# A change to a kernel

A Trainium2 kernel in raw Bass. Each change is traced through the code before it is run; then its result is given, and at the end why.

## The inputs

From the reference program:

~~~python
D_MODEL = 1024
BATCH = 1
SEQ = 128
DEPTH = 1
DEC_BATCH = 1
DEC_SEQ = 1024
PAST_LEN = 256
GRID_W = 64
GLA_HEADS = 4
GLA_DV = (D_MODEL // 2) // GLA_HEADS
GLA_DK = GLA_DV // 2
GLA_GATE_RANK = 16
GLA_GATE_NORM = 16.0
GLA_CHUNK = 64
HEAD_DIM = 64
ATT_HEADS = (D_MODEL // 2) // HEAD_DIM
KV_HEADS = ATT_HEADS // 4
Q_BLOCK = 128
ROPE_THETA = 10000.0
ROPE_AXIS_PAIRS = HEAD_DIM // 4
N_EXPERTS = 32
TOP_K = 4
EXPERT_FF = D_MODEL
SWIGLU_LIMIT = 7.0
SWIGLU_ALPHA = 1.702
RMS_EPS = 1e-6
SPLIT_SIZES = (GLA_HEADS * GLA_DK, GLA_HEADS * GLA_DK, GLA_HEADS * GLA_DV, GLA_HEADS * GLA_DV,
               GLA_GATE_RANK, GLA_GATE_RANK,
               ATT_HEADS * HEAD_DIM, KV_HEADS * HEAD_DIM, KV_HEADS * HEAD_DIM)
D_IN = sum(SPLIT_SIZES)
D_MIX = GLA_HEADS * GLA_DV + ATT_HEADS * HEAD_DIM
kernel_name = "hybrid_gla_gqa_moe_diffusion_step"
~~~

The reference program's inputs, by name, type and shape:

~~~text
x_prompt: float32 [1, 128, 1024]
x_sample: float32 [1, 1024, 1024]
c: float32 [1, 1024]
cache_k: float32 [1, 1, 256, 2, 64]
cache_v: float32 [1, 1, 256, 2, 64]
state_gla_fwd: float32 [1, 1, 4, 64, 128]
state_gla_bwd: float32 [1, 1, 4, 64, 128]
c_ctx: float32 [1024]
w_ada: float32 [1, 1024, 6144]
b_ada: float32 [1, 6144]
norm_mix: float32 [1, 1024]
w_in: float32 [1, 1024, 2336]
w_gate_f: float32 [1, 16, 256]
b_gate_f: float32 [1, 256]
w_gate_b: float32 [1, 16, 256]
b_gate_b: float32 [1, 256]
gla_norm: float32 [1, 128]
q_norm: float32 [1, 64]
k_norm: float32 [1, 64]
w_out: float32 [1, 1024, 1024]
norm_ffn: float32 [1, 1024]
w_router: float32 [1, 1024, 32]
b_router: float32 [1, 32]
w_gu: float32 [1, 32, 1024, 2048]
b_gu: float32 [1, 32, 2048]
w_down: float32 [1, 32, 1024, 1024]
b_down: float32 [1, 32, 1024]
final_norm: float32 [1024]
~~~

## The kernel

This version passes the check below. Parts that the changes do not touch are left out, as marked.

~~~python
import math
import itertools
import concourse.bass as bass
from concourse import mybir
from contextlib import ExitStack, contextmanager
P = 128
class Chain:
    def __init__(self, eng, sem):
        self.eng, self.sem, self.base, self.n = eng, sem, 0, 0
    def start(self, base=0):
        self.base, self.n = base, 0
    def link(self, ins):
        ins.then_inc(self.sem, 1)
        self.n += 1
        self.eng.wait_ge(self.sem, self.base + self.n)
def trunk_kernel(nc, t_in, t_out):
# ... lines 17 to 22 left out
    NT = NS + 1
    TOK = NT * P
# ... lines 25 to 30 left out
    NE = t_in["w_router"].shape[2]
    TOPK = 4
    FF = t_in["w_down"].shape[2]
    EPS = 1e-6
    H = 512
    KEYS = (NS + NC) * P
    C_LR, C_QB, C_KB = 1536, 1568, 2080
    LISTW = TOK
    PADS = P
    UNIT = 64
# ... lines 41 to 43 left out
    MAX_UNITS = TOK * TOPK // UNIT + NE
# ... lines 45 to 47 left out
    x1_d = hid("x_after_mixing", (TOK, DM))
    h2_d = hid("expert_inputs", ((TOK + PADS) * 2, DM), BF)
    moe_d = hid("expert_sums", (TOK + PADS, DM))
# ... lines 51 to 62 left out
    with ctx:
        W = 53200
        AR = ctx.enter_context(nc.sbuf_tensor("arena", [P, W], F32))
        PS = ctx.enter_context(nc.psum_tensor("psum", [P, 8 * H], F32))
        sems, past, stages = {}, [], [0]
        def sem(name):
            if name not in sems:
                sems[name] = nc.alloc_semaphore(name=f"{name}_{stages[0]}")
            return sems[name]
# ... lines 72 to 75 left out
        def stage(keep, clear_own=False):
            with nc.Block() as block:
                yield block
            held_on = "ident_in listed_out0 listed_out1 listed_in gathered added_up".split()
# ... lines 80 to 91 left out
        def ar(at, n, rows=P, r0=0):
            assert at + n <= W
            return AR[r0:r0 + rows, at:at + n]
        def r3(ap, a):
            return ap.rearrange("p (a b) -> p a b", a=a)
        qkT = r3(ar(0, 4 * TOK), 4)
        v_all = r3(ar(4608, NT * H), NT)
        ga_all = r3(ar(9216, NT * H), NT)
        qaT = r3(ar(13824, 4 * TOK), 4)
        kaT = ar(18432, TOK + NC * P)
        va = r3(ar(19840, (NT + NC) * P), NT + NC)
        lrT = ar(21248, TOK, 2 * RANK)
        w_in = r3(ar(22400, KT * DIN), KT)
# ... lines 105 to 127 left out
        def kept(n, rows=P):
            to[0] += n
            return ar(to[0] - n, n, rows)
        ident = kept(P)
        identb = kept(P // 2).bitcast(BF)
        pickrow = kept(4 * UNIT // 2).bitcast(BF)
        RING_A = [r3(ar(4608 + 4096 * i, 4096), KT) for i in range(4)]
        crow = ar(0, P, 2 * KT)
        scT = kept(2 * KT)
# ... lines 137 to 144 left out
        kf = r3(ar(22400, NT * H), NT)
        UX = ar(27008, NT * H).rearrange("p (g u c) -> p g u c", g=NT, u=4)
        ag = [ar(27008 + H * g, H) for g in (0, 1, 8, 2, 7, 3, 6, 4, 5)]
        S0 = r3(ar(31616, H), 4)
        RING_B = [r3(ar(32128 + 4096 * i, 4096), KT) for i in range(2)]
# ... lines 150 to 158 left out
        Sc = [r3(ar(49024 + H * i, H), 4) for i in range(2)]
# ... lines 160 to 162 left out
        oattT = r3(ar(36224, 4 * TOK), 4)
# ... lines 164 to 169 left out
        kc = r3(ar(51460, NC * P), NC)
        w_out = r3(ar(27008, KT * DM), KT)
# ... lines 172 to 174 left out
        x1 = ar(43520, DM)
        h2 = ar(44544, DM)
        mixT = [ar(45568, DM), ar(49984, DM)]
        h2T = ar(46592, DM)
        junkE = ar(47616, H).bitcast(mybir.dt.bfloat16)
# ... lines 180 to 187 stand in the diff
        w_lo = [[ar(slot(p, c), 1024).bitcast(BF) for c in range(CHUNKS)] for p in range(2)]
        w_hi = [[ar(slot(p, c - 2) + 1024, 1024).bitcast(BF) for c in range(CHUNKS)] for p in range(2)]
        xg, xT = ar(0, H).bitcast(BF), ar(H, H).bitcast(BF)
        gsig, uact = ar(2 * H, H), ar(3 * H, H)
        aT = ar(4 * H, H).bitcast(BF)
# ... lines 193 to 203 left out
        lrT1 = ar(21248, TOK, LR1)
        negh = kept(10)
        ss, msq, rstd = kept(1), kept(1), kept(1)
# ... lines 207 to 214 left out
        ent = sm(4 * TOPK).bitcast(I32)
        entries_of = [ent, ar(51360, 4 * TOPK).bitcast(I32)]
        slots_of = [sloti, ar(51376, TOPK).bitcast(I32)]
        logit, brt, picked, pickedsum, place, expert, spare = (sm(NE) for _ in range(7))
        tokid = kept(2 * NT + 1)
        padid = tokid[:, 2 * NT:2 * NT + 1]
        cnti, ntl, tstartf = sm(NE).bitcast(I32), sm(NE), sm(NE)
        tstart = kept(NE + 1).bitcast(I32)
        tlast = kept(NE).bitcast(I32)
        listed, held, moved = kept(2).bitcast(I32), kept(2 * DELAY + 2), kept(2 * DELAY)
        present = kept(2).bitcast(I32)
        assert to[0] <= W
        def bank(b, n=H, off=0):
            return PS[:, b * H + off:b * H + off + n]
        def bc(ap, n):
            p_, a_ = ap.shape
            return ap.unsqueeze(2).broadcast_to([p_, a_, n])
        def wait(eng, sem_, value):
            eng.wait_ge(sem_, value)
            if not isinstance(value, int):
                eng.wait_ge(sem("ident_in"), 16)
        def settle(eng, steps):
            eng.sem_inc(sem(steps), 1)
        ADA1 = (2, 3, 0, 1)
        W_PIECES = ((C_LR, 32 + H), (C_KB, 2 * P), (0, H), (512, H), (1024, H))
        with stage("pads_out gate_w_in") as block:
            def tiles(eng, body):
                body(0, 0, 1, False)
                with eng.Fori(0, NS // 2) as i:
# ... lines 244 to 246 left out
            def _(sp):
                sp.dma_start(crow[0:KT, :], t_in["c"][0].rearrange("(j p) -> j p", p=P)).then_inc(sem("cond_in"), 16)
                sp.dma_start(crow[KT:2 * KT, :], t_in["c_ctx"].rearrange("(j p) -> j p", p=P)).then_inc(sem("cond_in"), 16)
                sp.dma_start(ident, t_in["ident"]).then_inc(sem("ident_in"), 16)
# ... lines 251 to 271 left out
                with sp.Fori(0, NS // 2 - 1) as i:
# ... lines 273 to 278 left out
            def _(act):
# ... lines 280 to 294 left out
                act.dma_start(tokid, t_in["tokid"]).then_inc(sem("norms_in"), 16)
                act.dma_start(expert, spread(t_in["expert_id"])).then_inc(sem("norms_in"), 16)
# ... lines 297 to 303 left out
                def body(g, b, n, latent):
                    nb, nn = 1 - b, (n if b == 0 else n + 1)
                    wait(act, sem(f"x_in{nb}"), nn * 16)
                    wait(act, sem("x_normed"), g + 1)
                    nc.scalar.activation(xjunk, xs[nb], ACT.Square, accum_out=ss).then_inc(sem("x_squared"), 1)
                    wait(act, sem("proj_qb"), g + 1)
                    wait(act, sem("rotated"), g)
                    nc.scalar.activation(sq[:, 0:H], bank(2), ACT.Square).then_inc(sem("qb_squared"), 1)
                    wait(act, sem("proj_kv"), g + 1)
                    wait(act, sem("lr_transposed"), g)
                    nc.scalar.activation(lrs, bank(3, 32), ACT.Copy).then_inc(sem("lr_staged"), 1)
                    nc.scalar.activation(va[:, ds(g, 1), :], bank(3, P, 32 + P).unsqueeze(1), ACT.Copy).then_inc(sem("va_kept"), 1)
                    nc.scalar.activation(sq[:, H:H + P], bank(3, P, 32), ACT.Square).then_inc(sem("kb_squared"), 1)
                    wait(act, sem("x_transposed"), g + 2)
                    wait(act, sem("proj_ga"), g)
                    nc.scalar.activation(hT[nb], PS[:, 0:DM], ACT.Copy).then_inc(sem("hT_ready"), 1)
                    wait(act, sem("proj_qk"), g + 1)
                    wait(act, sem("qk_transposed"), g)
                    nc.scalar.activation(qks, bank(4), ACT.Copy).then_inc(sem("qk_staged"), 1)
                    wait(act, sem("qk_transposed"), g + 1)
                    nc.scalar.activation(qkT[:, :, ds(g * P, P)], r3(bank(7), 4), ACT.Copy).then_inc(sem("qkT_kept"), 1)
                    wait(act, sem("proj_ga"), g + 1)
                    wait(act, sem("ga_kept"), g)
                    nc.scalar.activation(sg, bank(6), ACT.Sigmoid).then_inc(sem("ga_sig"), 1)
                    wait(act, sem("lr_transposed"), g + 1)
                    nc.scalar.activation(kaT[:, ds(g * P, P)], bank(7, P), ACT.Copy)
                    nc.scalar.activation(lrT[:, ds(g * P, P)], PS[0:32, 7 * H + P:7 * H + 2 * P], ACT.Copy).then_inc(sem("lrT_kept"), 1)
                act.wait_ge(sem("x_transposed"), 1)
                nc.scalar.activation(hT[0], PS[:, 0:DM], ACT.Copy).then_inc(sem("hT_ready"), 1)
                tiles(act, body)
            @block.gpsimd
            def _(pool):
# ... lines 336 to 341 left out
                nc.gpsimd.tensor_copy(identb, ident).then_inc(sem("const_set"), 1)
# ... lines 343 to 354 left out
                def body(g, b, n, latent):
                    norm_x(g + 2)
                    wait(pool, sem("qk_mean"), g + 1)
                    nc.gpsimd.tensor_tensor(rq, vq, negh, ALU.pow).then_inc(sem("qk_rstd"), 1)
                    wait(pool, sem("qk_scaled"), g + 1)
                    wait(pool, sem("rotated"), g)
                    for lo, m, half in ((0, NH, 0), (H, NKV, 1)):
                        nc.gpsimd.tensor_tensor(r3(qw[:, lo:lo + m * HD], m), r3(qn[:, lo:lo + m * HD], m),
                                                nw[:, half * HD:half * HD + HD].unsqueeze(1).broadcast_to([P, m, HD]),
                                                ALU.mult).then_inc(sem("qk_weighted"), 1)
                    if latent:
                        wait(pool, sem("qk_weighted"), g * 2 + 2)
                        wait(pool, sem(f"rope_in{b}"), (n if b else n - 1) * 16)
                        S2 = rope[b][:, HD:2 * HD]
                        pairs = lambda ap, o: ap.rearrange("p (h c two) -> p h c two", h=NH + NKV, two=2)[:, :, :, o]
                        for o in range(2):
                            nc.gpsimd.tensor_tensor(pairs(qn, o), pairs(qw, 1 - o),
                                                    S2.rearrange("p (c two) -> p c two", two=2)[:, :, o].unsqueeze(1)
                                                    .broadcast_to([P, NH + NKV, HD // 2]),
                                                    ALU.mult).then_inc(sem("swapped"), 1)
                    wait(pool, sem("ga_kept"), g + 1)
                    gg = ga_all[:, ds(g, 1), :].rearrange("p a (h c) -> p (a h) c", h=GH)
                    nc.gpsimd.tensor_tensor(gg, gg, gn.unsqueeze(1).broadcast_to([P, GH, DV]), ALU.mult).then_inc(sem("ga_done"), 1)
                tiles(pool, body)
            @block.vector
            def _(dve):
# ... lines 381 to 389 left out
                def part_keep(i):
                    dve.wait_ge(sem("ada1_parted"), i + 1)
                    nc.vector.tensor_tensor(parts1[i], bank(4 + i % 2), bias1[:, ADA1[i] * H:(ADA1[i] + 1) * H], ALU.add).then_inc(sem("part1_kept"), 1)
                def scale_keep(i):
                    for k, mods in enumerate((mAc, mA)):
                        at = slice((ADA1[i] - 2) * H, (ADA1[i] - 1) * H)
                        dve.wait_ge(sem("mod1_summed"), 2 * i + k + 1)
                        nc.vector.scalar_tensor_tensor(mods[0][:, at], bank(6 + k), 1.0, nrow[:, at], ALU.add, ALU.mult).then_inc(sem("scale_kept"), 1)
# ... lines 398 to 404 left out
                def norm_x(g, slot, nload, mods):
                    wait(dve, sem("x_squared"), g + 1)
                    nc.vector.tensor_scalar(msq, ss, 1.0 / DM, EPS, ALU.mult, ALU.add).then_inc(sem("x_mean"), 1)
                    wait(dve, sem("x_rstd"), g + 1)
                    own.link(nc.vector.scalar_tensor_tensor(xs[slot], xs[slot], rstd, mods[0], ALU.mult, ALU.mult))
                    if isinstance(g, int):
                        dve.wait_ge(sem("shift_kept"), 3 + g)
                    nc.vector.tensor_tensor(xs[slot], xs[slot], mods[1], ALU.add).then_inc(sem("x_normed"), 1)
# ... lines 413 to 415 left out
                def body(g, b, n, latent):
# ... lines 417 to 419 left out
                    own.link(nc.vector.tensor_reduce(ssq, r3(sq, NH + NKV), AX.X, ALU.add))
                    nc.vector.tensor_scalar(vq, ssq, 1.0 / HD, EPS, ALU.mult, ALU.add).then_inc(sem("qk_mean"), 1)
                    wait(dve, sem("qk_rstd"), g + 1)
                    nc.vector.tensor_tensor(r3(qn[:, 0:H], NH), r3(bank(2), NH), bc(rq[:, 0:NH], HD), ALU.mult).then_inc(sem("q_scaled"), 1)
                    nc.vector.tensor_tensor(r3(qn[:, H:H + P], NKV), r3(bank(3, P, 32), NKV), bc(rq[:, NH:NH + NKV], HD),
                                            ALU.mult).then_inc(sem("qk_scaled"), 1)
                    if latent:
# ... lines 427 to 429 left out
                        own.link(nc.vector.tensor_tensor(r3(sq, NH + NKV), r3(qw, NH + NKV),
# ... lines 431 to 434 left out
                        nc.vector.tensor_tensor(by_head(qr, "r v"), by_head(sq, "v r"), by_head(qn, "v r"), ALU.add)
                        nc.vector.tensor_tensor(qr[:, H:H + P], sq[:, H:H + P], qn[:, H:H + P], ALU.add).then_inc(sem("rotated"), 1)
# ... lines 437 to 443 left out
                    nc.vector.tensor_copy(qaT[:, :, ds(g * P, P)], r3(bank(2), 4)).then_inc(sem("qaT_kept"), 1)
# ... lines 445 to 448 left out
            def _(pe):
                def x_transpose(g, slot):
                    wait(pe, sem("x_normed"), g + 1)
                    wait(pe, sem("hT_ready"), g)
                    for j in range(KT):
                        last = nc.tensor.transpose(PS[:, j * P:(j + 1) * P], xs[slot][:, j * P:(j + 1) * P], ident)
# ... lines 455 to 463 left out
                nc.tensor.transpose(bank(7, 2 * KT), crow, ident[0:2 * KT, 0:2 * KT]).then_inc(sem("condT_made"), 1)
# ... lines 465 to 488 left out
                def body(g, b, n, latent):
# ... lines 490 to 520 left out
                    nc.tensor.transpose(PS[0:32, 7 * H + P:7 * H + 2 * P], lrs, ident).then_inc(sem("lr_transposed"), 1)
# ... lines 522 to 533 left out
        with stage("pads_out cache_in") as block:
# ... lines 535 to 681 left out
            def _(dve):
# ... lines 683 to 709 left out
                def add(i):
# ... lines 711 to 724 left out
                def ada_scaled(n):
# ... lines 726 to 728 left out
                    nc.vector.scalar_tensor_tensor(mrow2[n % 2], bank(7)[0:2, :], 1.0, nrow2, ALU.add, ALU.mult).then_inc(sem("mod2_ready"), 1)
# ... lines 730 to 736 left out
                def mean(s):
                    dve.wait_ge(sem("o_squared"), s + 1)
                    nc.vector.tensor_scalar(vo4, so4, 1.0 / DV, EPS * HD, ALU.mult, ALU.add).then_inc(sem("o_mean"), 1)
# ... lines 740 to 885 left out
        with stage("pads_out mE_in w_out_in", clear_own=True) as block:
# ... lines 887 to 915 left out
            def _(pool):
# ... lines 917 to 923 left out
                for k, n in enumerate((2 * FF, FF)):
                    pool.wait_ge(sem("braw_in"), 16 * k + 16)
                    if k == 0:
                        nc.gpsimd.tensor_scalar(braw[:, FF:2 * FF], braw[:, FF:2 * FF], 1.0, None, ALU.add).then_inc(sem("up_bias_raised"), 1)
# ... lines 928 to 940 left out
            def _(act):
# ... lines 942 to 950 left out
                nc.scalar.activation(kaT[:, TOK:TOK + NC * P], bank(O_BANK, NC * P), ACT.Copy).then_inc(sem("kcT_kept"), 1)
# ... lines 952 to 954 left out
                nc.scalar.activation(pT[1][:, 0:NH * P], PS[:, T_BANKS[0] * H:(T_BANKS[0] + 2) * H], ACT.Copy).then_inc(sem("c_pT"), 1)
# ... lines 956 to 975 left out
            def _(dve):
# ... lines 977 to 983 left out
                def peaks(n, r):
# ... lines 985 to 988 left out
                    nc.vector.tensor_reduce(mx2[:, 0:1], PS[:, KEYS:3 * H], AX.X, ALU.max).then_inc(sem("shared_bank_read"), 1)
# ... lines 990 to 995 left out
                def close(g, mixed):
                    wait(dve, sem("mixed"), mixed)
                    wait(dve, sem("share_kept"), g + 1)
                    nc.vector.tensor_tensor(oattT[:, :, ds(g * P, P)], r3(bank(O_BANK), RG), r3(share, RG), ALU.mult).then_inc(sem("norm_done"), 1)
# ... lines 1000 to 1005 left out
                nc.vector.tensor_tensor(oattT[:, :, 0:P], r3(bank(O_BANK), RG), r3(share, RG), ALU.mult).then_inc(sem("norm_done"), 1)
                def cycle(t, r):
# ... lines 1008 to 1017 left out
                    if turns_on(t, r):
# ... lines 1019 to 1023 left out
                        nc.vector.tensor_copy(to, r3(bank(t_bank(r - 1, 4)), NKV)).then_inc(sem("pT_kept4"), 1)
# ... lines 1025 to 1028 left out
            def _(pe):
# ... lines 1030 to 1033 left out
                for hh in range(NH):
                    v, r = hh // RG, hh % RG
                    last = nc.tensor.matmul(PS[:, T_BANKS[0] * H + hh * P:T_BANKS[0] * H + (hh + 1) * P], qaT[heads_rows(v), r, 0:P],
                                            kaT[heads_rows(v), 0:P], start=True, stop=True)
                last.then_inc(sem("c_scored"), 1)
                def score(n, r):
                    wait(pe, sem("q_staged"), n + 1)
                    for v, lo, hi_ in ((0, 0, H), (1, 0, H // 2), (1, H // 2, H // 2 + H), (0, H, 2 * H), (1, H // 2 + H, KEYS), (0, 2 * H, KEYS)):
                        if (v, lo) == (0, 2 * H):
                            wait(pe, sem("shared_bank_scored"), n + 1)
                        ins = nc.tensor.matmul(PS[:, v * KEYS + lo:v * KEYS + hi_], qst[heads_rows(v), r * P:(r + 1) * P],
# ... lines 1045 to 1049 left out
                def spread_shares(shares):
                    for r in range(RG):
                        for v in range(NKV):
                            at = v * RG + r
                            last = nc.tensor.matmul(bank(T_BANKS[0])[heads_rows(v), r * P:(r + 1) * P],
                                                    shares[:, at:at + 1].broadcast_to([P, HD]), ident, start=True, stop=True)
# ... lines 1056 to 1059 left out
                for hh in range(NH):
                    last = nc.tensor.transpose(PS[:, T_BANKS[0] * H + hh * P:T_BANKS[0] * H + (hh + 1) * P], pr[1][:, hh * P:(hh + 1) * P], ident)
# ... lines 1062 to 1068 left out
                def cycle(t, r):
                    n = t * RG + r
                    m, q = n - 1, (r - 2) % RG
                    def turn(i):
# ... lines 1073 to 1075 left out
                        for at, (v, k) in enumerate(blocks):
                            last = nc.tensor.transpose(bank(t_bank(r - 1, i), P, at * P),
                                                       pr[(r - 1) % 2][:, v * KEYS + k * P:v * KEYS + (k + 1) * P], ident)
# ... lines 1079 to 1088 left out
                    early = isinstance(t, int) and t == 0 and r == 1
# ... lines 1090 to 1126 left out
        def raw_chunk(p, c):
            return r3(raw[p][c], 2)
        def arrived(p, c):
            return f"w_{('even', 'odd')[p]}{c}"
        LATE = NT - 1
        def latent_tiles(eng, body):
            body(1)
            with eng.Fori(0, (NT - 3) // 2) as i:
                body(i * 2 + 2, 0)
                body(i * 2 + 3, 1)
            body(LATE)
        def bound(eng, e):
            return eng.value_load(tstart[0:1, ds(e, 1)], min_val=0, max_val=MAX_UNITS)
        def last_unit(eng, e):
            return eng.value_load(tlast[0:1, ds(e, 1)], min_val=0, max_val=MAX_UNITS)
        def experts(eng, expert):
            expert(0, 0)
            with eng.Fori(0, (NE - 2) // 2) as i:
                expert(i * 2 + 1, 1)
                expert(i * 2 + 2, 0)
            expert(NE - 1, 1)
        def final(e):
            return isinstance(e, int) and e == NE - 1
        def expert_units(eng, body):
            def expert(e, p):
                s = 0 if isinstance(e, int) and e == 0 else bound(eng, e)
                n = bound(eng, e + 1)
                body(e, p, s, True)
                with eng.If_lt(eng.to_reg(s + 1), n):
                    with eng.Fori(s + 1, n) as j:
                        body(e, p, j, False)
            experts(eng, expert)
        def expert_units_dividing(eng, body):
            def between(e, p, s1, last):
                with eng.If_lt(eng.to_reg(s1), last):
                    with eng.Fori(s1, last) as j:
                        body(e, p, j, False, None)
            def expert(e, p):
                s = 0 if isinstance(e, int) and e == 0 else bound(eng, e)
# ... lines 1166 to 1169 left out
                last = last_unit(eng, e)
                with eng.If_lt(eng.to_reg(s), last):
# ... lines 1172 to 1174 left out
                with eng.If_lt(eng.to_reg(last), s + 1):
                    body(e, p, s, True, s + 1)
            experts(eng, expert)
# ... lines 1178 to 1187 left out
        opening = lambda j: isinstance(j, int)
# ... lines 1189 to 1191 left out
        def high(e, p, c):
            if isinstance(e, int) and e == 0 and c == 1:
                return ar(slot(1, CHUNKS - 2), 1024).bitcast(BF)
            return w_hi[p][c]
        with stage("") as block:
            @block.sync
            def _(sp):
                def load(e, p, c):
                    sp.dma_start(raw_chunk(p, c), chunk_src(e, c)).then_inc(sem(arrived(p, c)), 16)
                def tile(g, x_src):
                    wait(sp, sem("x1_made"), g)
                    sp.dma_start(xr, x_src).then_inc(sem("xr_in"), 16)
                    if isinstance(g, int) and g == 0:
# ... lines 1205 to 1209 left out
                    if isinstance(g, int) and g == LATE:
# ... lines 1211 to 1216 left out
                with sp.Fori(1, LATE) as g:
                    tile(g, x_lat[ds(g * P - P, P), :])
                tile(LATE, x_lat[(LATE - 1) * P:LATE * P, :])
# ... lines 1220 to 1230 left out
                sp.wait_ge(sem("first_listed"), 2)
                sp.wait_ge(sem("tiles_known"), 2)
                sp.wait_ge(sem("listed_out0"), 16 * TOPK * (NT + 1) // 2)
                sp.wait_ge(sem("listed_out1"), 16 * TOPK * (NT // 2))
# ... lines 1235 to 1243 left out
                def reload(e, p):
                    past, present = bound(sp, e - 1), bound(sp, e)
# ... lines 1246 to 1248 left out
                    for c in range(CHUNKS - 2, CHUNKS):
                        wait(sp, sem(f"used{c - 10}"), present)
                        load(e, p, c)
                with sp.Fori(0, (NE - 2) // 2) as i:
# ... lines 1253 to 1270 left out
            def _(pool):
                pool.wait_ge(sem("pads_out"), 16)
                def stage_mix(g, b):
                    wait(pool, sem("mix_transposed"), g)
                    nc.gpsimd.tensor_copy(mixs, ga_all[:, ds(g, 1), :].rearrange("p o c -> p (o c)")).then_inc(sem("mix_staged"), 1)
                    if not isinstance(g, int) or g >= 2:
                        wait(pool, sem("projected"), g - 1)
                    nc.gpsimd.tensor_copy(r3(mixT[b][:, H:2 * H], 4), oattT[:, :, ds(g * P, P)]).then_inc(sem("attT_made"), 1)
# ... lines 1279 to 1281 left out
                def scatter(b, odd):
                    wait(pool, sem("entries_made"), b + 1)
                    settle(pool, "pool_steps")
                    for k in range(TOPK):
# ... lines 1286 to 1291 left out
                pool.sem_inc(sem("x_turned"), 1)
# ... lines 1293 to 1296 left out
                def body(g, b=None):
                    b = g % 2 if b is None else b
                    if not isinstance(g, int) or g < LATE:
                        stage_mix(g + 1, 1 - b)
                    if not isinstance(g, int) or g >= 2:
                        scatter(g - 2, b)
                    norm(g)
                latent_tiles(pool, body)
                def gather(j):
                    wait(pool, sem("x_turned"), j + 1)
                    settle(pool, "pool_steps")
                    pool.indirect_dma_start(out=xg, out_offset=None, in_=h2_d,
                                            in_offset=bass.IndirectOffsetOnAxis(ap=present.bitcast(U32)[:, 0:1], axis=0)).then_inc(sem("gathered"), 16)
                scatter(LATE - 1, 1 - LATE % 2)
                pool.wait_ge(sem("h2_made"), NT)
                nc.gpsimd.memset(yo, 0.0).then_inc(sem("y_made"), DELAY)
                pool.wait_ge(sem("h2_out"), 16 * NT)
# ... lines 1314 to 1320 stand in the diff
                    nc.gpsimd.tensor_copy(moved, held[:, 0:2 * DELAY]).then_inc(sem("moved_made"), 1)
                    wait(pool, sem("moved_made"), j + 1)
                    settle(pool, "pool_steps")
                    if fresh:
                        nc.gpsimd.tensor_copy(held[:, 0:2], present.bitcast(F32)).then_inc(sem("taken"), 1)
                    else:
                        pool.sem_inc(sem("taken"), 1)
                    nc.gpsimd.tensor_copy(held[:, 2:2 * DELAY + 2], moved).then_inc(sem("taken"), 1)
                def add_up(j):
                    wait(pool, sem("taken"), j * 2 + 2)
                    wait(pool, sem("y_made"), j + 1)
                    settle(pool, "pool_steps")
                    pool.indirect_dma_start(out=moe_halves,
                                            out_offset=bass.IndirectOffsetOnAxis(ap=held.bitcast(U32)[:, 2 * DELAY:2 * DELAY + 1], axis=0),
                                            in_=yo, in_offset=None, compute_op=ALU.add).then_inc(sem("added_up"), 16)
                def fetch(e, at):
                    row = nc.s_assert_within(e * LISTW + at * UNIT, 0, (NE - 1) * LISTW + TOK - UNIT,
                                             skip_runtime_bounds_check_because="an expert has at most TOK rows, in TOK / 64 units")
                    pairs = list_d[ds(row, UNIT), :].rearrange("t (h w) -> t h w", h=2)
                    for h in range(2):
                        pool.dma_start(listed[group(h), :], pairs[:, h, :]).then_inc(sem("listed_in"), 16)
                def body(j, following):
                    if following is not None:
                        fetch(*following)
# ... lines 1345 to 1367 stand in the diff
                wait(pool, sem("gathered"), T * 16)
                gather(T)
                for i in range(DELAY):
                    shift(T + i, False)
                    add_up(T + i)
                wait(pool, sem("added_up"), T * 16 + 16 * DELAY)
                wait(pool, sem("gathered"), T * 16 + 16)
                pool.sem_inc(sem("all_added"), 1)
# ... lines 1376 to 1379 left out
            def _(act):
                def turned_mix(g, b):
                    wait(act, sem("mix_transposed"), g + 1)
                    if not isinstance(g, int) or g >= 2:
# ... lines 1384 to 1393 left out
                def turned_h2(b):
                    wait(act, sem("h2_transposed"), b + 1)
                    wait(act, sem("routed"), b)
                    nc.scalar.activation(h2T, PS[:, 4 * H:6 * H], ACT.Copy).then_inc(sem("h2T_made"), 1)
                def gates_exp(b):
                    wait(act, sem("top_made"), b + 1)
                    nc.scalar.activation(exg, top8[:, 0:TOPK], ACT.Exp, bias=ntop, accum_out=gsum).then_inc(sem("gates_exp"), 1)
# ... lines 1401 to 1415 left out
                def body(g, b=None):
                    b = g % 2 if b is None else b
                    turned_h2(g - 1)
                    if not isinstance(g, int) or g < LATE:
                        turned_mix(g + 1, 1 - b)
                    if g == 1:
                        act.wait_ge(sem("rows_cleared"), 2)
                        bias_gu(0)
                        bias_dn(0)
                    if g == LATE - 1:
                        act.wait_ge(sem("mix_staged"), 5)
                        hi(0, 0, 0)
                    if g == LATE:
                        hi(0, 0, 1)
                    square(g)
                    gates_exp(g - 1)
                    if g == LATE:
                        hi(0, 0, 2)
                    else:
                        h2_hi(g)
# ... lines 1436 to 1438 left out
                act.wait_ge(sem("routed"), LATE)
# ... lines 1440 to 1442 left out
                h2_hi(LATE)
                hi(0, 0, 3)
                gates_exp(LATE)
# ... lines 1446 to 1458 left out
                def result(j):
                    act.wait_ge(sem("used11"), j + 1)
                    wait(act, sem("taken"), j * 2 + 2 * (DELAY + 1))
# ... lines 1462 to 1468 left out
                def body(e, p, j, first, n):
                    last = n is not None
                    chunks = chunks_to_divide(e, p, first, last)
                    def divide(count):
                        for at in itertools.islice(chunks, count):
                            hi(*at)
                    if last:
                        divide(2 if first else 1)
                    if not opening(j):
                        act_hi(j - 1)
                    sigmoid(j)
                    if last:
                        wait(act, sem("used4"), n)
                        bias_gu(e + 1)
                    divide(2)
                    if opening(j):
                        act.wait_ge(sem("x_turned"), 3)
                        act.wait_ge(sem("used7"), 1)
                        nc.scalar.activation(xT, bank(B_X).bitcast(BF), ACT.Copy).then_inc(sem("xT_made"), 1)
                    else:
                        keep_x(j + 1)
                    divide(2 if first else 1)
                    if not opening(j):
                        result(j - 1)
                        if first:
                            bias_dn(e)
                    divide(None)
# ... lines 1496 to 1503 left out
            def _(dve):
                own = Chain(dve, sem("own_e"))
                NORM_LINKS, PICK_LINKS, ENTER_LINKS = 1, 7, 5
                def front(g):
                    gate = mE[1 if isinstance(g, int) and g == 0 else 0][0]
                    wait(dve, sem("projected"), g + 1)
                    wait(dve, sem("x1_out"), g * 16)
                    nc.vector.tensor_tensor(x1, PS[:, 0:DM], gate, ALU.mult).then_inc(sem("mix_gated"), 1)
                    wait(dve, sem("mix_gated"), g + 1)
                    wait(dve, sem("xr_in"), g * 16 + 16)
                    nc.vector.tensor_tensor(x1, x1, xr, ALU.add).then_inc(sem("x1_made"), 1)
                def norm(g):
                    _, scale, shift = mE[1 if isinstance(g, int) and g == 0 else 0]
                    wait(dve, sem("x1_squared"), g + 1)
                    nc.vector.tensor_scalar(msq, ss, 1.0 / DM, EPS, ALU.mult, ALU.add).then_inc(sem("x1_mean"), 1)
                    wait(dve, sem("x1_rstd"), g + 1)
                    wait(dve, sem("h2_transposed"), g)
                    if isinstance(g, int) and g == LATE:
                        for i, done in enumerate(("h2_half_made", "h2_made")):
                            part = slice(i * H, (i + 1) * H)
                            own.link(nc.vector.scalar_tensor_tensor(h2[:, part], x1[:, part], rstd, scale[:, part], ALU.mult, ALU.mult))
                            nc.vector.tensor_tensor(h2[:, part], h2[:, part], shift[:, part], ALU.add).then_inc(sem(done), 1)
                        return
                    own.link(nc.vector.scalar_tensor_tensor(h2, x1, rstd, scale, ALU.mult, ALU.mult))
                    nc.vector.tensor_tensor(h2, h2, shift, ALU.add).then_inc(sem("h2_made"), 1)
# ... lines 1529 to 1534 left out
                def pick(b):
                    wait(dve, sem("routed"), b + 1)
                    own.link(nc.vector.tensor_tensor(logit, bank(6, NE), brt, ALU.add))
                    settle(dve, "dve_steps")
                    own.link(nc.vector.max(out=top8, in_=logit))
                    settle(dve, "dve_steps")
                    own.link(nc.vector.max_index(out=top8i, in_max=top8, in_values=logit))
                    nc.vector.tensor_scalar(ntop, top8[:, 0:1], -1.0, None, ALU.mult).then_inc(sem("top_made"), 1)
                    own.link(nc.vector.tensor_copy(idxf, top8i))
                    own.link(nc.vector.tensor_scalar(picked, expert, idxf[:, 0:1], None, ALU.is_equal))
                    for k in range(1, TOPK):
                        ins = nc.vector.scalar_tensor_tensor(picked, expert, idxf[:, k:k + 1], picked, ALU.is_equal, ALU.add)
                        if k < TOPK - 1:
                            own.link(ins)
                    ins.then_inc(sem("picked_made"), 1)
                def first_list():
# ... lines 1551 to 1556 stand in the diff
                    own.link(nc.vector.tensor_scalar(gates, exg, gcp, None, ALU.mult))
                    wait(dve, sem("placed"), b + 1)
                    own.link(nc.vector.scalar_tensor_tensor(place, expert, float(LISTW), bank(7, NE), ALU.mult, ALU.add))
                    dve.wait_ge(sem("first_summed"), b)
# ... lines 1561 to 1567 stand in the diff
                        first_list()
                    if b >= 2:
                        dve.wait_ge(sem(f"listed_out{b % 2}"), 64 * (b // 2))
                    entries, slotn = entries_of[b % 2], slots_of[b % 2]
                    pairs = lambda ap, o: ap.rearrange("p (k h w) -> p k h w", k=TOPK, h=2)[:, :, :, o]
                    own.link(nc.vector.tensor_copy(pairs(entries.bitcast(F32), 1), bc(gates, 2)))
                    nc.vector.tensor_copy(pairs(entries, 0), tokid[:, b * 2:b * 2 + 2].unsqueeze(1).broadcast_to([P, TOPK, 2]))
                    for k in range(TOPK):
                        ins = nc.vector.scalar_tensor_tensor(spares[:, k], expert, idxf[:, k:k + 1], place, ALU.is_equal, ALU.mult,
                                                             accum_out=slotf[:, k:k + 1])
                    own.link(ins)
                    nc.vector.tensor_copy(slotn, slotf).then_inc(sem("entries_made"), 1)
                def lo(e, p, c):
                    wait(dve, sem(f"hi_made{c}"), e + 1)
                    nc.vector.tensor_tensor(w_lo[p][c], raw[p][c], high(e, p, c), ALU.subtract).then_inc(sem(f"lo_made{c}"), 1)
                front(0)
                norm(0)
                assert own.n == NORM_LINKS
# ... lines 1586 to 1595 stand in the diff
                    own.start(NORM_LINKS + (g - 1) * (NORM_LINKS + PICK_LINKS) + ((g - 2) * ENTER_LINKS if entered else 0))
                    if entered:
                        enter(g - 2)
                    if g >= LATE - 1:
                        lo(0, 0, g - LATE + 1)
                    front(g)
                    pick(g - 1)
                    norm(g)
                    assert own.n == NORM_LINKS + PICK_LINKS + ENTER_LINKS * entered + (g == LATE), own.n
# ... lines 1605 to 1607 left out
                enter(LATE - 1)
                split(LATE)
                pick(LATE)
                enter(LATE)
                dve.wait_ge(sem("counted"), 1)
# ... lines 1613 to 1618 stand in the diff
                nc.vector.tensor_scalar(tlast, tstartf, -1.0, None, ALU.add).then_inc(sem("tiles_known"), 1)
                own = Chain(dve, sem("own_f"))
                LINKS = 1
                def act_lo(j):
                    wait(dve, sem("ahi_made"), j + 1)
# ... lines 1624 to 1627 left out
                def up(j):
# ... lines 1629 to 1631 left out
                    own.link(nc.vector.tensor_scalar(uact, bank(B_UP), 8.0, -6.0, ALU.min, ALU.max))
# ... lines 1633 to 1635 left out
                dve.wait_ge(sem("last_entries_sent"), 1)
# ... lines 1637 to 1639 left out
                def body(e, p, j, first, n):
                    last = n is not None
                    chunks = chunks_to_divide(e, p, first, last)
                    def divide(count):
                        for at in itertools.islice(chunks, count):
                            lo(*at)
                    if last:
                        divide(1)
                    if not opening(j):
                        act_lo(j - 1)
                    if last:
                        divide(1)
                    swish(j)
                    divide(1)
                    up(j)
                    divide(None)
# ... lines 1656 to 1659 left out
                def summed(g):
                    dve.wait_ge(sem(f"ys_in{g}"), 16)
                    own_g.link(nc.vector.tensor_tensor(ys[g], ys[g], mG[1 if g == 0 else 0], ALU.mult))
                    nc.vector.tensor_tensor(ys[g], ys[g], x1s[g], ALU.add).then_inc(sem("final_summed"), 1)
                dve.wait_ge(sem("x1_back"), 16 * (NT + 3))
                summed(0)
                for g in range(NT):
# ... lines 1667 to 1669 left out
                    nc.vector.tensor_scalar(msqG[:, g:g + 1], ssG[:, g:g + 1], 1.0 / DM, EPS, ALU.mult, ALU.add).then_inc(sem("final_mean"), 1)
# ... lines 1671 to 1679 left out
            def _(pe):
                pe.wait_ge(sem("mE_in"), 16 * 6)
                pe.wait_ge(sem("w_out_in"), 16 * (KT // 2 + NKV))
                def turn_mix(g):
                    wait(pe, sem("mix_staged"), g + 1)
                    wait(pe, sem("mixT_made"), g)
                    for j in range(KT // 2):
                        last = nc.tensor.transpose(bank(2, P, j * P), mixs[:, j * P:(j + 1) * P], ident)
# ... lines 1688 to 1698 left out
                def turn_h2(b):
                    wait(pe, sem("h2_made"), b + 1)
                    wait(pe, sem("h2T_made"), b)
                    for j in range(KT):
                        last = nc.tensor.transpose(PS[:, 4 * H + j * P:4 * H + (j + 1) * P], h2[:, j * P:(j + 1) * P], ident)
                    last.then_inc(sem("h2_transposed"), 1)
                def turn_half(i, done):
                    for j in range(4 * i, 4 * i + 4):
                        last = nc.tensor.transpose(PS[:, 4 * H + j * P:4 * H + (j + 1) * P], h2[:, j * P:(j + 1) * P], ident)
# ... lines 1708 to 1715 left out
                    wait(pe, sem("picked_made"), b + 1)
                    wait(pe, sem("entries_made"), b)
                    nc.tensor.matmul(bank(7, NE), upper, picked, start=True, stop=False)
                    nc.tensor.matmul(bank(7, NE), ones, pickedsum, start=False, stop=True).then_inc(sem("placed"), 1)
                def first_sum(b):
# ... lines 1721 to 1731 stand in the diff
                project(0, 0, 0)
                project(0, 1, 0)
                pe.wait_ge(sem("w_rt_in"), 16)
                def body(g, b=None):
                    b = g % 2 if b is None else b
                    project(g, 0, b)
                    if not isinstance(g, int) or g >= 2:
                        rank(g - 2)
                    turn_h2(g - 1)
                    if not isinstance(g, int) or g < LATE:
                        turn_mix(g + 1)
                    project(g, 1, b)
                    route(g - 1)
                    if not isinstance(g, int) or g >= 2:
                        first_sum(g - 2)
                body(1)
                body(2)
                with pe.Fori(0, (NT - 5) // 2) as i:
                    body(i * 2 + 3, 1)
                    body(i * 2 + 4, 0)
                body(LATE - 1)
                body(LATE)
                rank(LATE - 1)
                pe.wait_ge(sem("h2_half_made"), 1)
                pe.wait_ge(sem("h2T_made"), LATE)
# ... lines 1757 to 1760 left out
                pe.wait_ge(sem("top_made"), LATE)
# ... lines 1762 to 1766 left out
                first_sum(LATE - 1)
                rank(LATE)
                first_sum(LATE)
                pe.wait_ge(sem("entries_made"), NT)
                nc.tensor.matmul(bank(6, NE), ones, pickedsum, start=True, stop=True).then_inc(sem("counted"), 1)
                def turn_x(j):
                    wait(pe, sem("gathered"), j * 16 + 16)
# ... lines 1774 to 1777 left out
                def turn_act(j):
                    wait(pe, sem("act_made"), j + 1)
                    for k in range(4):
                        last = nc.tensor.transpose(bank(B_ACT, P, k * P), uact[:, k * P:(k + 1) * P], ident)
                    last.then_inc(sem("act_turned"), 1)
                def bias(b, rows, first):
                    for g in range(2):
                        nc.tensor.matmul(bank(b)[group(g)], pickrow[:, (first + g) * UNIT:(first + g + 1) * UNIT], rows, start=True, stop=False)
                def product(b, parts, p, c, e1):
                    wait(pe, sem(f"lo_made{c}"), e1)
                    wh, wl = r3(high(e1 - 1, p, c), 2), r3(w_lo[p][c], 2)
# ... lines 1789 to 1808 left out
                def body(e, p, j, first):
                    wait(pe, sem("b_gu_in"), e * 16 + 16)
                    if not opening(j):
                        wait(pe, sem("g_made"), j)
                    bias(B_GATE, rows_gu, 0)
                    wait(pe, sem("xT_made"), j + 1)
                    for c in range(4):
                        product(B_GATE, x_parts, p, c, e + 1)
                    if not opening(j):
                        turn_act(j - 1)
                        turn_x(j + 1)
                        wait(pe, sem("act_made"), j)
                    bias(B_UP, rows_gu, 2)
                    for c in range(4, 8):
                        product(B_UP, x_parts, p, c, e + 1)
                    if opening(j):
                        turn_x(j + 1)
                    if not opening(j):
                        down(j - 1, 1 - p if first else p, e if first else e + 1)
# ... lines 1828 to 1837 left out
def constants(NS, NT, NE, LISTW, HD, grid_w=64, theta=10000.0):
    import numpy as np
    out = {"ident": np.eye(P, dtype=np.float32)}
# ... lines 1841 to 1848 left out
    out["tokid"] = np.concatenate([halves, 2 * NT * P + row], 1).astype(np.float32)
# ... lines 1850 to 1883 left out
~~~

## The check

Each version is built for the chip and then run in the instruction-level simulator with its race detector on. The run must end, and the outputs must be finite and agree with the reference within bounds. A version can fail by a data race, a semaphore race, a deadlock, NaN or inf, wrong values, a read of memory that it has not written, or a refusal by the build. The simulator fills memory that was never written with NaN and refuses most reads of bytes that still belong to an earlier tile.

## Change 1, to the kernel above

~~~diff
--- before.py
+++ after.py
@@ -180,8 +180,9 @@
         w_rt = r3(ar(48128, KT * NE), KT)
         h2s = ar(6144, DM).bitcast(BF)
         spares = r3(ar(51072, TOPK * NE), TOPK)
-        iota, chosen, tokf = ar(51200, UNIT), ar(51264, UNIT), ar(51328, NT)
-        padrow, first_row, gate0 = r3(ar(51340, 4), 2), ar(51344, 2), ar(51348, TOPK)
+        iota, chosen, tokf, tokf1 = ar(51700, 2 * UNIT), ar(51560, 2 * UNIT), ar(51328, NT), ar(51540, NT)
+        padrow, first_row, gate0 = r3(ar(51384, 8), 2), ar(51392, 3), ar(51348, TOPK)
+        sent_mark = ar(51396, 1)
         SLOTS = 2 * CHUNKS
         slot = lambda p, c: 3584 + 2048 * ((5 + CHUNKS * p + c) % SLOTS)
         raw = [[ar(slot(p, c), 2048) for c in range(CHUNKS)] for p in range(2)]
@@ -1314,7 +1315,7 @@
                 pool.wait_ge(sem("first_listed"), 2)
                 gather(0)
                 scatter(LATE, LATE % 2)
-                pool.sem_inc(sem("last_entries_sent"), 1)
+                nc.gpsimd.memset(sent_mark, 0.0).then_inc(sem("last_entries_sent"), 1)
                 def shift(j, fresh):
                     wait(pool, sem("added_up"), j * 16)
                     settle(pool, "pool_steps")
@@ -1345,23 +1346,35 @@
                     shift(j, True)
                     add_up(j)
                     if following is not None:
-                        wait(pool, sem("listed_in"), j * 32 + 32)
-                        wait(pool, sem("gathered"), j * 16 + 16)
-                        wait(pool, sem("taken"), j * 2 + 2)
-                        settle(pool, "pool_steps")
-                        nc.gpsimd.tensor_copy(present, listed).then_inc(sem("present_kept"), 1)
-                        wait(pool, sem("present_kept"), j + 1)
+                        wait(pool, sem("listed_in"), j * 32)
+                        take_list(j)
                         gather(j + 1)
+                def take_list(j):
+                    wait(pool, sem("gathered"), j * 16 + 16)
+                    wait(pool, sem("taken"), j * 2 + 2)
+                    settle(pool, "pool_steps")
+                    nc.gpsimd.tensor_copy(present, listed).then_inc(sem("present_kept"), 1)
+                    wait(pool, sem("present_kept"), j + 1)
                 def units(e):
                     s, last = bound(pool, e), last_unit(pool, e)
                     with pool.If_lt(pool.to_reg(s), last):
                         with pool.Fori(s, last) as j:
                             body(j, (e, j + 1 - s))
                     body(last, None if final(e) else (e + 1, 0))
+                shift(0, True)
+                pool.wait_ge(sem("first_listed"), 4)
+                take_list(0)
+                gather(1)
+                add_up(0)
                 pool.wait_ge(sem("listed_out0"), 16 * TOPK * (NT + 1) // 2)
                 pool.wait_ge(sem("listed_out1"), 16 * TOPK * (NT // 2))
                 pool.wait_ge(sem("tiles_known"), 2)
-                with pool.Fori(0, NE - 1) as e:
+                last = last_unit(pool, 0)
+                with pool.If_lt(pool.to_reg(1), last):
+                    with pool.Fori(1, last) as j:
+                        body(j, (0, j + 1))
+                body(last, (1, 0))
+                with pool.Fori(1, NE - 1) as e:
                     units(e)
                 units(NE - 1)
                 T = pool.value_load(tstart[0:1, NE:NE + 1], min_val=0, max_val=MAX_UNITS)
@@ -1551,6 +1564,8 @@
                     dve.wait_ge(sem("first_summed"), NT)
                     nc.vector.tensor_copy(present[:, 0:1], bank(3, 1)).then_inc(sem("first_listed"), 1)
                     nc.vector.tensor_copy(present[:, 1:2].bitcast(F32), bank(3, 1, 1)).then_inc(sem("first_listed"), 1)
+                    nc.vector.tensor_copy(listed[:, 0:1], bank(3, 1, 3)).then_inc(sem("first_listed"), 1)
+                    nc.vector.tensor_copy(listed[:, 1:2].bitcast(F32), bank(3, 1, 2)).then_inc(sem("first_listed"), 1)
                 def enter(b):
                     wait(dve, sem("gates_exp"), b + 1)
                     own.link(nc.vector.reciprocal(gcp, gsum))
@@ -1561,7 +1576,8 @@
                     nc.vector.tensor_scalar(chosen, iota, place[:, 0:1], picked[:, 0:1], ALU.is_equal, ALU.mult)
                     nc.vector.scalar_tensor_tensor(gate0, idxf[:, 0:TOPK], 0.0, gates, ALU.is_equal, ALU.mult,
                                                    accum_out=first_row[:, 1:2])
-                    nc.vector.tensor_scalar(first_row[:, 0:1], place[:, 0:1], -2.0, tokf[:, b:b + 1],
+                    nc.vector.tensor_scalar(first_row[:, 0:1], place[:, 0:1], -2.0, tokf[:, b:b + 1], ALU.mult, ALU.add)
+                    nc.vector.tensor_scalar(first_row[:, 2:3], place[:, 0:1], -2.0, tokf1[:, b:b + 1],
                                             ALU.mult, ALU.add).then_inc(sem("first_chosen"), 1)
                     nc.vector.tensor_tensor(pickedsum, pickedsum, picked, ALU.add)
                     if b == LATE:
@@ -1586,10 +1602,14 @@
                 nc.vector.memset(rows_gu, 0.0).then_inc(sem("rows_cleared"), 1)
                 nc.vector.memset(rows_dn, 0.0).then_inc(sem("rows_cleared"), 1)
                 nc.vector.tensor_copy(iota[:, 0:NE], expert)
-                nc.vector.tensor_scalar(iota[:, NE:UNIT], expert, float(NE), None, ALU.add)
-                nc.vector.tensor_scalar(tokf, tokid[:, 0:2 * NT].rearrange("p (t h) -> p t h", h=2)[:, :, 0], float(-2 * TOK), None, ALU.add)
-                nc.vector.memset(padrow[:, :, 1], 0.0)
-                nc.vector.tensor_scalar(padrow[:, :, 0], tokid[:, 0:2], float(2 * TOK), None, ALU.add).then_inc(sem("first_ready"), 1)
+                for k in range(1, 4):
+                    nc.vector.tensor_scalar(iota[:, k * NE:(k + 1) * NE], expert, float(k * NE), None, ALU.add)
+                low_tokens = tokid[:, 0:2 * NT].rearrange("p (t h) -> p t h", h=2)[:, :, 0]
+                nc.vector.tensor_scalar(tokf, low_tokens, float(-2 * TOK), None, ALU.add)
+                nc.vector.tensor_scalar(tokf1, low_tokens, float(2 * UNIT - 2 * TOK), None, ALU.add)
+                nc.vector.memset(padrow[:, :, 1:3], 0.0)
+                nc.vector.tensor_scalar(padrow[:, :, 0], tokid[:, 0:2], float(2 * TOK), None, ALU.add)
+                nc.vector.tensor_scalar(padrow[:, :, 3], tokid[:, 0:2], float(2 * TOK), None, ALU.add).then_inc(sem("first_ready"), 1)
                 dve.wait_ge(sem("first_ready"), 1)
                 def body(g, b=None):
                     entered = not isinstance(g, int) or g >= 2
@@ -1613,6 +1633,7 @@
                 own.link(nc.vector.tensor_scalar(cnti, bank(6, NE), float(UNIT - 1), None, ALU.add))
                 own.link(nc.vector.tensor_scalar(cnti, cnti, 6, None, ALU.arith_shift_right))
                 own.link(nc.vector.tensor_scalar(ntl, cnti, 1.0, None, ALU.max))
+                own.link(nc.vector.tensor_scalar(ntl[:, 0:1], ntl[:, 0:1], 2.0, None, ALU.max))
                 own.link(nc.vector.memset(tstart[:, 0:1], 0))
                 own.link(nc.vector.tensor_tensor_scan(tstartf, ones[:, 0:NE], ntl, 0.0, ALU.mult, ALU.add))
                 nc.vector.tensor_copy(tstart[:, 1:NE + 1], tstartf).then_inc(sem("tiles_known"), 1)
@@ -1721,11 +1742,12 @@
                     if isinstance(b, int) and b == 0:
                         wait(pe, sem("first_ready"), 1)
                         for h in range(2):
-                            nc.tensor.matmul(PS[64 * h:64 * h + 64, 3 * H:3 * H + 2], ident[:, 0:UNIT], padrow[:, h, :], start=True, stop=False)
+                            nc.tensor.matmul(PS[64 * h:64 * h + 64, 3 * H:3 * H + 4], ident[:, 0:UNIT], padrow[:, h, :], start=True, stop=False)
                     wait(pe, sem("first_chosen"), b + 1)
-                    for h in range(2):
-                        last = nc.tensor.matmul(PS[64 * h:64 * h + 64, 3 * H:3 * H + 2], chosen, first_row, start=False,
-                                                stop=(isinstance(b, int) and b == LATE))
+                    for u in range(2):
+                        for h in range(2):
+                            last = nc.tensor.matmul(PS[64 * h:64 * h + 64, 3 * H + 2 * u:3 * H + 2 * u + 2], chosen[:, u * UNIT:(u + 1) * UNIT],
+                                                    first_row[:, u:u + 2], start=False, stop=(u == 1 and isinstance(b, int) and b == LATE))
                     last.then_inc(sem("first_summed"), 1)
                 turn_mix(0)
                 turn_mix(1)
~~~

### Trace

1. The hunks in order.
 - Layout: `iota` 51700..51828, `chosen` 51560..51688, `tokf1` 51540..51549 (NT = 9), `padrow` 51384..51392, `first_row` 51392..51395, new `sent_mark` at 51396.
 - Pool: `last_entries_sent` is now raised by `nc.gpsimd.memset(sent_mark, 0.0)` rather than `pool.sem_inc`.
 - Pool: `take_list` is split out; unit 0 is peeled before the `listed_out` and `tiles_known` waits; the `listed_in` wait becomes `j * 32`.
 - DVE `first_list`: two more copies, into `listed`; `first_listed` reaches 4.
 - DVE `enter`: a third column of `first_row`.
 - DVE setup: wider `iota`, `tokf1`, four-column `padrow`.
 - DVE: `ntl[:, 0:1]` is raised to at least 2.
 - PE `first_sum`: four columns of bank 3, two matmuls per half.

2. Is the second unit's arithmetic right? `padrow` for half h is [2p+h+2·TOK, 0, 0, 2p+h+2·TOK], if `tokid[:, 0:2]` holds 2p+h (built in left-out lines). For a token t at place q = 64+i, the chosen column gives -2q + 2t + 128 - 2·TOK. Adding 2i+h+2·TOK yields 2t+h. For unit 0, q = i also yields 2t+h. Unit 1 multiplies `first_row[:, 1:3]` = [gate, row], so column 2 holds the gate and column 3 the row. `bank(3, 1, 3)` goes to `listed[:, 0:1]` and `bank(3, 1, 2)` to column 1, which agrees. An absent token leaves a pad row and gate 0.

3. Do the accumulation bits hold? The first matmul with `start=True` covers columns 0..3 on 64 partitions per half, so it sets the bits of all four columns. The later matmuls with `start=False` add to disjoint column pairs. Columns 0..1 never see `stop=True`. The Trainium skill, PSUM page, says `last_mm` has no observable effect, so the sum is sound on the chip.

4. Are `chosen` and `first_row` overwritten while PE reads them? `dve.wait_ge(sem("first_summed"), b)` precedes the writes of tile b, and the increment stands on the last of the four matmuls. `first_chosen` has moved to the third-column write, the last one, so it follows the others on DVE. `iota` is 4 × 32 = 128 wide, all written from `expert`. Setup is followed by the wait on `first_ready`.

5. Does the unit count still fit? Expert 0 has at most c/64 + 2 units when c = 0; the others have at most c/64 + 1, and strictly less for any that holds tokens. The total is below 72 + 33 = 105, so at most 104, which equals `MAX_UNITS`. The added `own.link` keeps the chain in order, and the assertion on `own.n` lies inside the earlier loop. The chain is replaced by `own_f` afterwards.

6. Run Pool. `gather(0)`, the scatter of tile 8 and the memset come first.
 - `shift(0, True)` raises `taken` to 2 after copying `present` into `held`. `first_listed` ≥ 4 then orders DVE's `listed` writes. `take_list(0)` needs `gathered` 16 and `taken` 2, and raises `present_kept` to 1.
 - `gather(1)` needs `x_turned` 2: one from the initial `sem_inc`, one from PE turning unit 0, which needs `gathered` 16 only as printed. No cycle appears.
 - `add_up(0)` needs `y_made` 1, already `DELAY`.
 - First trip j = 1: the first fetch follows `present_kept` ≥ 1, so it cannot overwrite an unread `listed`. Then `listed_in` reaches 32 = 1·32, `gathered` must reach 32, and `present_kept` becomes 2.
 - A middle unit j has had j fetches, so j·32 agrees. The last unit passes None and takes no list. With `last` = 1 the loop is skipped and `body(1, (1, 0))` fetches expert 1.

 Does `fetch(1, 0)` hand a plain integer to `s_assert_within`? It does, and the builder's treatment is not printed. The value 1152 is inside the bounds.

7. Does the early `add_up(0)` touch anything not ready? It adds zeros to the rows named by the initial `held`. The clearing of `moe_d` and the first write of `held` are in left-out lines.

8. What else uses the new addresses? `CHUNKS` is 12, since chunks 10 and 11 wait on `used{c - 10}` and `used11` is the last. Thus `SLOTS` is 24 and slot 23 spans 3584 + 2048·23 = 50688 to 52736. It is `slot(1, 6)`, because 5 + 12 + 6 = 23. So expert 1's chunk 6 lands on all the new buffers, `sent_mark` included. That is why SP waits before loading there. Where the `sm` and `kept` areas start is left out; an overlap of `iota` with them cannot be judged.

9. Do SP's waits cover each new buffer? The printed ones are `first_listed` ≥ 2, `tiles_known` ≥ 2 and both `listed_out` totals. `iota`, `chosen`, `first_row`, `padrow` and `tokf1` are finished before DVE's wait on `first_summed` NT and so before `first_listed` 2. The third and fourth copies read PSUM and write `listed`, outside the slot if `kept` lies above 52736. These close.

10. Does any of those waits cover the memset of `sent_mark`? Pool issues `scatter(LATE, LATE % 2)` and then the memset. `listed_out0` reaching 320 proves the scatter's data landed; the scatter was issued before the memset, so its semaphore says nothing of an instruction behind it. `first_listed` and `tiles_known` come from DVE before `dve.wait_ge(sem("last_entries_sent"), 1)`, so DVE passes nothing on either. The Trainium skill, in its architecture overview, says engines run in parallel and synchronize only through semaphores. The old `pool.sem_inc` wrote no SBUF byte, so SP never needed this order.

11. Might a left-out line close it? Lines 1235 to 1243 follow SP's waits and probably hold the loads of expert 1. A wait there on work that DVE does after `last_entries_sent` would order it. Nothing printed makes chunk 6 depend on such work: `w_hi[0]` and `w_lo[0]` never occupy slot 23, so no use by expert 0 is a reason to wait. In time the scatter's completion is likely to be later than a one-column memset, so values would not suffer; only an order check would object.

12. Weighing: list arithmetic, counts and unit bounds close. The leading fault is the unordered pair of Pool's memset of `sent_mark` at 51396 and SP's load of expert 1 chunk 6 over 50688..52736, which would be reported as a data race. Layout overlap in unseen lines and the integer `fetch(1, 0)` rank lower. The forecast is a race, tempered by the unseen SP lines.

Verdict before the run: it fails with a data race (chance of passing: 42 in 100).

### Result

The version failed with a data race.

~~~text
RaceCondition: Single-core race (core 0)
WRITE(arena) without proper synchronization with prior op WRITE(arena) which is Pool instruction #237, but this WRITE is only synchronized with Pool instructions through #226. The current op is SDMA packets on HWDGE queue of SP (qSPDynamicHW) engines 0,1,2,3,4,5,6,7,8,9,10,11,12,13,14,15 (#152 on engine 0).
Prior Instruction I-4352 :  PL Memset out=[dt.float32@arena_set+51396:[[53200, 128], [1, 1]]] mode=Const constant=0  update:S[last_entries_sent_3]++1
Current Instruction I-3870 :  SP DMACopy wait:S[listed_out1_3]>=256 out=[dt.float32@arena_set+50688:[[53200, 128], [1024, 2], [1, 1024]]] in=[dt.float32@in_w_gu_set+3146752:[[2048, 128], [262144, 2], [1, 1024]]] queue=qSPDynamicHW mode=Copy oob_is_err=True cce_op=AluOpType.bypass single_packet=False ant_dge_precooked=True  update:S[w_odd6_3]+=16
~~~

## Trying a fix

Steps 10 and 12 found this. Pool #237 is the memset of `sent_mark` at 51396; SP's I-3870, signalling `w_odd6_3`, covers 50688..52736 but is synchronized with Pool only through #226. SP needs the completion that `last_entries_sent` carries; waiting there keeps the memset-backed signal.

~~~diff
--- before.py
+++ after.py
@@ -1231,4 +1231,5 @@
                 load(1, 1, 5)
                 sp.wait_ge(sem("first_listed"), 2)
+                sp.wait_ge(sem("last_entries_sent"), 1)
                 sp.wait_ge(sem("tiles_known"), 2)
                 sp.wait_ge(sem("listed_out0"), 16 * TOPK * (NT + 1) // 2)
~~~

The increment stands on the memset itself, so SP issues chunk 6 only after that write. Pool reaches the memset after `gather(0)` and the last scatter, neither of which needs chunk 6, so no printed cycle appears. No semaphore total changes. The remaining risk is a second fault hidden by this one, in the unseen layout, the early `add_up(0)`, or the plain integers given to `fetch`. Passing is more likely than not. Chance of passing: 73 in 100.

The patched version passed the check.

The run confirms that SP's wait on `last_entries_sent` orders the memset before the load, and it shows no second fault that the check finds; the patched version was not run on a chip. The patch cures the race and keeps the memset. SP's loads after the waits may no longer start before the memset ends, though only chunk 6 of expert 1 needs that. Placing `sent_mark` outside the weight slots is another place to mend.

## Why change 1 failed

The rule is the message's, and the Trainium skill's architecture overview agrees: engines run in parallel and synchronize only through semaphores. A wait on DMAs that Pool issued earlier therefore does not cover an instruction issued behind them. Before the change, `pool.sem_inc` wrote no byte of SBUF, so SP needed no wait for that increment.

On a chip, a memset landing after the load would zero one weight per partition. That is a real hazard, though the memset stands directly behind the scatter whose completion SP awaits, so a loss is unlikely (not run).

The trace in hindsight. The forecast was right. Step 10 decided it, after step 8 placed the new buffer in slot 23.

Several steps leaned on unseen lines: step 2 on how `tokid` is built, step 7 on the clearing of `moe_d` and the first `held`, step 8 on where `sm` and `kept` begin, and step 11 on SP's lines before the load. The result settles step 11: no hidden wait ordered the pair.

The patched version keeps the integer `fetch(1, 0)`, the early `add_up(0)` and the layout of `iota` and `chosen`, and passes, so those doubts fell away in the simulator. Step 11's remark that values would not suffer was a guess about timing and stays not run.

To carry over. When a bare semaphore increment becomes an instruction that writes memory, check who later reuses the written bytes and whether that user's waits cover this instruction. A wait on a DMA that the same engine issued earlier does not.
